# A change to a kernel

A Trainium2 kernel in Tile for eight cores. Each change is traced through the code before it is run; then its result is given, and at the end why.

## The inputs

From the reference program:

~~~python
D_MODEL = 1024
BATCH = 1
SEQ = 512
DEPTH = 2
POOL_WIDTH = D_MODEL // 4
FOURIER_WIDTH = D_MODEL // 4
ATTN_WIDTH = D_MODEL // 2
POOL_WINDOWS = (2, 4, 8, 16)
N_POOL_GROUPS = len(POOL_WINDOWS)
POOL_GROUP_DIM = POOL_WIDTH // N_POOL_GROUPS
N_FOURIER_GROUPS = 4
FOURIER_GROUP_DIM = FOURIER_WIDTH // N_FOURIER_GROUPS
ATTN_HEADS = 4
ATTN_HEAD_DIM = ATTN_WIDTH // (2 * ATTN_HEADS)
ATTN_V_DIM = 2 * ATTN_HEAD_DIM
Q_BLOCK = 128
D_FF = 2816
IN_COLS = POOL_WIDTH + FOURIER_WIDTH + 3 * ATTN_WIDTH
NORM_EPS = 1e-6
kernel_name = "hybrid_pool_fourier_diffattn_macaron_encoder"
_drawn_inputs = setup_float32
def setup_float32(seed: int = 0) -> dict:
    key = jax.random.key(0)
    ks = jax.random.split(key, 24)
    f32 = jnp.float32
    def nrm(k, shape, fan_in):
        return jax.random.normal(k, shape, f32) * (fan_in ** -0.5)
    def gain(k, shape):
        return 1.0 + 0.05 * jax.random.normal(k, shape, f32)
    return {
        "x": jax.random.normal(ks[0], (BATCH, SEQ, D_MODEL), f32),
        "ffn1_norm": gain(ks[1], (DEPTH, D_MODEL)),
        "ffn1_w_gate": nrm(ks[2], (DEPTH, D_MODEL, D_FF), D_MODEL),
        "ffn1_w_up": nrm(ks[3], (DEPTH, D_MODEL, D_FF), D_MODEL),
        "ffn1_w_down": nrm(ks[4], (DEPTH, D_FF, D_MODEL), D_FF),
        "mix_norm": gain(ks[5], (DEPTH, D_MODEL)),
        "w_in": nrm(ks[6], (DEPTH, D_MODEL, IN_COLS), D_MODEL),
        "pool_w": nrm(ks[7], (DEPTH, N_POOL_GROUPS, POOL_GROUP_DIM, POOL_GROUP_DIM), POOL_GROUP_DIM),
        "pool_scale": gain(ks[8], (DEPTH, POOL_WIDTH)),
        "fourier_w": nrm(ks[9], (DEPTH, FOURIER_WIDTH, FOURIER_WIDTH), FOURIER_WIDTH),
        "lam_q1": 0.1 * jax.random.normal(ks[10], (DEPTH, ATTN_HEAD_DIM), f32),
        "lam_k1": 0.1 * jax.random.normal(ks[11], (DEPTH, ATTN_HEAD_DIM), f32),
        "lam_q2": 0.1 * jax.random.normal(ks[12], (DEPTH, ATTN_HEAD_DIM), f32),
        "lam_k2": 0.1 * jax.random.normal(ks[13], (DEPTH, ATTN_HEAD_DIM), f32),
        "attn_head_norm": gain(ks[14], (DEPTH, ATTN_WIDTH)),
        "w_out": nrm(ks[15], (DEPTH, D_MODEL, D_MODEL), D_MODEL),
        "ffn2_norm": gain(ks[16], (DEPTH, D_MODEL)),
        "ffn2_w_gate": nrm(ks[17], (DEPTH, D_MODEL, D_FF), D_MODEL),
        "ffn2_w_up": nrm(ks[18], (DEPTH, D_MODEL, D_FF), D_MODEL),
        "ffn2_w_down": nrm(ks[19], (DEPTH, D_FF, D_MODEL), D_FF),
        "final_norm": gain(ks[20], (D_MODEL,)),
    }
def setup_float32(seed=0):
    import zlib
    import numpy as np
    out = dict(_drawn_inputs(seed))
    spreads = {}
    factors = {'lam_k1': 2.683}
    for name, (base, spread) in spreads.items():
        noise = np.random.default_rng([zlib.crc32(name.encode()), seed]).standard_normal(out[name].shape)
        drawn = base * np.exp(spread * noise) if base else spread * noise
        out[name] = __import__('jax').numpy.asarray(drawn.astype(out[name].dtype))
    for name, factor in factors.items():
        out[name] = (out[name] * factor).astype(out[name].dtype)
    return out
def setup_inputs():
    return {k: jnp.asarray(v).astype(jnp.bfloat16) for k, v in setup_float32(0).items()}
~~~

## The kernel

This version passes the check below. Parts that the changes do not touch are left out, as marked.

~~~python
import math
import ml_dtypes
import numpy as np
import concourse.bass as bass
from concourse import mybir
F32 = mybir.dt.float32
BF = mybir.dt.bfloat16
I32 = mybir.dt.int32
AF = mybir.ActivationFunctionType
OP = mybir.AluOpType
ET = mybir.EngineType
GROUPS = [list(range(8))]
EPS = 1e-6
WINDOWS = (2, 4, 8, 16)
SLOPES = [2.0 ** (-8.0 * (i + 1) / 4) for i in range(4)]
def input_shard_spec():
    s = ("core_a", "core_b", "hbm")
    return {
        "ffn1_w_gate": (None, None, s),
        "ffn1_w_up": (None, None, s),
        "ffn1_w_down": (None, s, None),
        "ffn2_w_gate": (None, None, s),
        "ffn2_w_up": (None, None, s),
        "ffn2_w_down": (None, s, None),
    }
def _bf(a):
    return np.ascontiguousarray(a).astype(ml_dtypes.bfloat16)
def _tables():
    p = np.arange(128)
    eye = np.eye(128)
    ident = _bf(np.concatenate([eye, 0.5 * eye, np.ones((128, 128))], axis=1))
    s = np.arange(512)
    ang = 2 * np.pi * ((s[:, None] * s[None, :]) % 512) / 512
    cs = np.stack([np.cos(ang), -np.sin(ang)], 0) / math.sqrt(512)
    dft = _bf(cs.reshape(2, 4, 128, 512).transpose(2, 0, 1, 3).reshape(128, 4096))
    pool = np.zeros((4, 512, 512))
    for g, w in enumerate(WINDOWS):
        left = w // 2
        right = w - 1 - left
        for t in range(512):
            lo, hi = max(t - left, 0), min(t + right + 1, 512)
            pool[g, lo:hi, t] += 1.0 / (hi - lo)
            pool[g, t, t] -= 1.0
    band = np.zeros((4, 128, 4, 144))
    for k in range(4):
        c0, c1 = max(0, 128 * k - 8), min(512, 128 * k + 136)
        band[:, :, k, : c1 - c0] = pool[:, 128 * k : 128 * k + 128, c0:c1]
    pool = _bf(band.reshape(512, 576))
    c = np.arange(64)
    a2 = 2 * np.pi * ((c[:, None] * c[None, :]) % 64) / 64
    cc, sc = np.cos(a2) / 8.0, np.sin(a2) / 8.0
    csm = np.zeros((2, 64, 64))
    for b in range(2):
        csm[b, :, 0:32] = cc[:, 32 * b : 32 * b + 32]
        csm[b, :, 32:64] = sc[:, 32 * b : 32 * b + 32]
    csm = _bf(csm.reshape(128, 64))
    y = np.arange(1024) - 384
    win = -np.abs(p[:, None] - y[None, :]).astype(np.float32)
    bias = np.concatenate([win * sl for sl in SLOPES], axis=0).astype(np.float32)
    lam = np.zeros((2, 258), np.float32)
    for l in range(2):
        lam[l, l * 128 : (l + 1) * 128] = -1.0
        lam[l, 256] = 0.8 - 0.6 * math.exp(-0.3 * l)
        lam[l, 257] = 1.0
    return ident, dft, pool, csm, bias, lam
def kernel(tc, ins, outs):
    nc = tc.nc
    PE, ACT, DVE, SP = nc.tensor, nc.scalar, nc.vector, nc.sync
    t_id, t_dft, t_pool, t_csm, t_bias, t_lam = [
        nc.inline_tensor(a, name=n)
        for a, n in zip(_tables(), ("c_id", "c_dft", "c_pool", "c_csm", "c_bias", "c_lam"))
    ]
    rank = SP.partition_id()
    arank = ACT.partition_id()
    head, qh = rank // 2, rank % 2
    ahead, aqh = arank // 2, arank % 2
    import contextlib
    with contextlib.ExitStack() as st:
        cpool = st.enter_context(tc.sbuf_pool(name="const", bufs=1))
        wpool = st.enter_context(tc.sbuf_pool(name="work", bufs=2))
        psum = st.enter_context(tc.psum_pool(name="psum", bufs=1))
        st.enter_context(tc.manual_schedule(engines={ET.PE, ET.Activation, ET.DVE, ET.Pool, ET.SP}))
        def big(shape, dt=F32):
            return psum.tile(shape, dt, name="big", tag="big", bufs=4)
        def aux(shape, dt=F32):
            return psum.tile(shape, dt, name="aux", tag="aux", bufs=1)
        def ssum(shape, dt=F32):
            return psum.tile(shape, dt, name="ss", tag="ss", bufs=1)
        def gated(dma, on):
            if on is not None:
                tc.add_manual_dep(
                    dma.ins, on.ins.name,
                    mybir.DependencyInfo(mybir.DependencyClass.Sync, mybir.DependencyReason.DATA),
                    reason="pace",
                )
        x2 = ins["x"][0] if len(ins["x"].shape) == 3 else ins["x"]
        xo = cpool.tile([32, 2, 1024], BF, name="xo")
        ident = cpool.tile([128, 384], BF, name="ident")
        rows0 = cpool.tile([8, 128], BF, name="rows0")
        rows = cpool.tile([60, 128], BF, name="rows")
        dum = cpool.tile([1, 2], F32, name="dum")
        DVE.memset(dum[:], 0.0)
        def warm_table(func):
            ACT.activation(dum[:, 1:2], dum[:, 0:1], func)
        ACT.dma_start(out=ident[:], in_=t_id[:, :])
        SP.dma_start(out=xo[:, 0, :], in_=x2[bass.ds(rank * 32, 32), :])
        ACT.dma_start(out=rows0[:], in_=ins["ffn1_norm"][0].rearrange("(k p) -> k p", p=128))
        SP.dma_start(out=xo[:, 1, :], in_=x2[bass.ds(rank * 32 + 256, 32), :])
        nc.gpsimd.memset(rows[:], 0.0)
        warm_table(AF.Silu)
        I1 = ident[:, 0:128]
        I05 = ident[:, 128:256]
        ONES = ident[:, 256:384]
        def load_rows():
            for i, nm in enumerate(("ffn1_norm", "mix_norm", "ffn2_norm")):
                nc.gpsimd.dma_start(out=rows[i * 16 : i * 16 + 16, :], in_=ins[nm][:, :].rearrange("l (k p) -> (l k) p", p=128))
            nc.gpsimd.dma_start(out=rows[48:56, :], in_=ins["final_norm"][:].rearrange("(k p) -> k p", p=128))
        def load_rows2(on):
            gated(SP.dma_start(out=rows[56:58, :], in_=ins["attn_head_norm"][:, bass.ds(head * 128, 128)]), on)
            gated(SP.dma_start(out=rows[58:60, 0:64], in_=ins["pool_scale"][:, bass.ds(head * 64, 64)]), on)
        wg, wu, wd = {}, {}, {}
        def ffn_loads(l, f):
            wg[l, f] = cpool.tile([128, 8, 352], BF, name=f"wg{l}{f}", tag=f"wg{f}")
            wu[l, f] = cpool.tile([128, 8, 352], BF, name=f"wu{l}{f}", tag=f"wu{f}")
            wd[l, f] = cpool.tile([128, 3, 1024], BF, name=f"wd{l}{f}", tag=f"wd{f}")
            g = ins[f"ffn{f}_w_gate"][l].rearrange("(k p) c -> p k c", p=128)
            u = ins[f"ffn{f}_w_up"][l].rearrange("(k p) c -> p k c", p=128)
            d = ins[f"ffn{f}_w_down"][l]
            out = []
            for k in (0, 4):
                out.append(lambda on, k=k: gated(SP.dma_start(out=wg[l, f][:, k : k + 4, :], in_=g[:, k : k + 4, :]), on))
                out.append(lambda on, k=k: gated(SP.dma_start(out=wu[l, f][:, k : k + 4, :], in_=u[:, k : k + 4, :]), on))
            out.append(lambda on: gated(SP.dma_start(out=wd[l, f][:, 0:2, :], in_=d[0:256, :].rearrange("(k p) c -> p k c", p=128)), on))
            out.append(lambda on: gated(SP.dma_start(out=wd[l, f][0:96, 2, :], in_=d[256:352, :]), on))
            return out
        first = ffn_loads(0, 1)
        for fn in first[:2]:
            fn(None)
        win, woa, wop, wof, fw, pw = {}, {}, {}, {}, {}, {}
        def mix_alloc(l):
            win[l] = cpool.tile([128, 8, 448], BF, name=f"win{l}", tag="win")
            woa[l] = cpool.tile([128, 1024], BF, name=f"woa{l}", tag="woa")
            wop[l] = cpool.tile([64, 1024], BF, name=f"wop{l}", tag="wop")
            wof[l] = cpool.tile([128, 2, 1024], BF, name=f"wof{l}", tag="wof")
            fw[l] = cpool.tile([64, 256], BF, name=f"fw{l}", tag="fw")
            pw[l] = cpool.tile([32, 64], BF, name=f"pw{l}", tag="pw")
        def mix_loads(l):
            mix_alloc(l)
            W = ins["w_in"][l].rearrange("(k p) c -> p k c", p=128)
            WO = ins["w_out"][l]
            out = []
            for o, base, n, mul in ((128, 1024, 128, head), (0, 512, 128, head), (256, 1536, 128, head)):
                out.append(lambda on, o=o, base=base, n=n, mul=mul: gated(
                    SP.dma_start(out=win[l][:, :, o : o + n], in_=W[:, :, bass.ds(mul * n + base, n)]), on))
            def small(on):
                gated(SP.dma_start(out=win[l][:, :, 384:416], in_=W[:, :, bass.ds(rank * 32, 32)]), on)
                gated(SP.dma_start(out=win[l][:, :, 416:448], in_=W[:, :, bass.ds(rank * 32 + 256, 32)]), on)
            out.append(small)
            def wo(on):
                gated(SP.dma_start(out=fw[l][:], in_=ins["fourier_w"][l][bass.ds(head * 64, 64), :]), on)
                gated(SP.dma_start(out=pw[l][:], in_=ins["pool_w"][l].rearrange("g c d -> (g c) d")[bass.ds(rank * 32, 32), :]), on)
                gated(SP.dma_start(out=wof[l][:], in_=WO[256:512, :].rearrange("(k p) c -> p k c", p=128)), on)
            out.append(wo)
            def wo2(on):
                gated(SP.dma_start(out=wop[l][:], in_=WO[bass.ds(head * 64, 64), :]), on)
                gated(SP.dma_start(out=woa[l][:], in_=WO[bass.ds(head * 128 + 512, 128), :]), on)
            out.append(wo2)
            return out
        dft = cpool.tile([128, 2, 4, 512], BF, name="dft")
        pmat = cpool.tile([128, 4, 144], BF, name="pmat")
        csm = cpool.tile([64, 64], BF, name="csm")
        bias = cpool.tile([128, 2, 512], F32, name="bias")
        def ld_small(on):
            gated(SP.dma_start(out=csm[:], in_=t_csm[bass.ds(qh * 64, 64), :]), on)
        def ld_bias(on):
            for h in range(2):
                gated(SP.dma_start(out=bias[:, h, :], in_=t_bias[bass.ds(head * 128, 128), bass.ds((384 - 256 * h) - qh * 128, 512)]), on)
        def ld_dft(on, i):
            gated(SP.dma_start(out=dft[:, i], in_=t_dft[:, i * 2048 : (i + 1) * 2048].rearrange("p (k t) -> p k t", k=4)), on)
        def ld_pool(on):
            gated(SP.dma_start(out=pmat[:], in_=t_pool[bass.ds(head * 128, 128), :].rearrange("p (k t) -> p k t", k=4)), on)
        res = [psum.tile([128, 8, 32], F32, name=f"res{h}", bufs=1) for h in range(2)]
        gcol0 = cpool.tile([128, 8], F32, name="gcol0")
        for h in range(2):
            if h == 1:
                tp0 = ssum([128, 8], BF)
                PE.transpose(tp0[:], rows0[:], I1[0:8, 0:8])
                DVE.tensor_copy(gcol0[:], tp0[:])
            for d in range(8):
                PE.matmul(res[h][:, d, :], xo[:, h, d * 128 : (d + 1) * 128], I1[0:32, 0:32],
                          start=(d == 0), stop=(d == 7), skip_group_check=True)
        gcol = cpool.tile([128, 60], F32, name="gcol")
        def gains():
            tp = aux([128, 60], BF)
            PE.transpose(tp[:], rows[:], I1[0:60, 0:60])
            DVE.tensor_copy(gcol[:], tp[:])
            DVE.tensor_scalar(out=gcol[:, 48:56], in0=tp[:, 48:56], scalar1=0.375, scalar2=None, op0=OP.mult)
        hT = [cpool.tile([128, 8, 8, 32], BF, name=f"hT{h}") for h in range(2)]
        recv = [cpool.tile([128, 8, 256], BF, name=f"recv{h}") for h in range(2)]
        send = [cpool.tile([128, 8, 8, 32], BF, name=f"send{h}") for h in range(2)]
        class Block:
            def __init__(self, outs_):
                self.outs = outs_
                self.cm = tc.collective(replica_groups=GROUPS, shared_outs=outs_, sems=len(outs_))
                self.cc = self.cm.__enter__()
                self.left = len(outs_)
            def fire(self, i, in_ap, **kw):
                sem = self.cc.sems[i]
                inc = self.cc.remote_dma_broadcast_einops(self.outs[i], in_ap, remote_sem=sem, **kw)
                self.cc.wait_inc(sem, inc, acquire=[self.outs[i]])
                self.left -= 1
                if self.left == 0:
                    self.cm.__exit__(None, None, None)
        def keep_warm(n, dst=None):
            t = big([128, 512]) if dst is None else dst
            for _ in range(n):
                PE.matmul(t[:, 0:256], ONES, ident[:, 0:256], start=True, stop=True, skip_group_check=True)
        def flat(t):
            return t.rearrange("p a b c -> p a (b c)")
        def flat4(t):
            return t.rearrange("p a b c -> p (a b c)")
        hTq = [flat4(hT[h][:]).rearrange("p (q r k i) -> p q r k i", q=2, r=8, k=8) for h in range(2)]
        sendq = [[flat4(send[h][:])[:, q * 1024 : (q + 1) * 1024].rearrange("p (s d i) -> p s d i", s=8, d=8) for q in range(2)] for h in range(2)]
        recvq = [[recv[h][:].rearrange("p a b -> p (a b)")[:, q * 1024 : (q + 1) * 1024].rearrange("p (r f) -> p r f", r=8) for q in range(2)] for h in range(2)]
        A2A = dict(rearrange="R p S f -> S p R f")
        AG = dict(repeat="R p f -> S p R f")
        state = {}
        def open_chain(h):
            state["blk"] = Block([recv[h][:], flat(hT[h][:])])
        def fire_a2a(h, i=0):
            state["blk"].fire(i, flat(send[h][:]), **A2A)
        def reduce_in(h, scale_ap):
            def go():
                for r in range(8):
                    PE.matmul(res[h][:].rearrange("p a b -> p (a b)"), scale_ap, recv[h][:, r, :],
                              start=False, stop=(r == 7), skip_group_check=True)
            return go
        def reduce_pre(h, scale_ap):
            box = {}
            def add():
                box["t"] = wpool.tile([128, 4, 256], BF, name="radd", bufs=1)
                DVE.tensor_tensor(out=box["t"][:], in0=recv[h][:, 0:4, :], in1=recv[h][:, 4:8, :], op=OP.add)
            def go():
                for r in range(4):
                    PE.matmul(res[h][:].rearrange("p a b -> p (a b)"), scale_ap, box["t"][:, r, :],
                              start=False, stop=(r == 3), skip_group_check=True)
            return add, go
        def reduce_q(h, q, scale_ap):
            for r in range(8):
                mm = PE.matmul(res[h][:, :, q * 16 : q * 16 + 16], scale_ap, recvq[h][q][:, r, :],
                               start=False, stop=(r == 7), skip_group_check=True)
            return mm
        def rsqrt_steps(src, scale, n, eps=EPS, parts=128, ready=False):
            t = wpool.tile([128, 5, n], F32, name=f"rq{n}")
            v, y, a, b, r = (t[:parts, i] for i in range(5))
            steps = []
            if ready:
                v = src
            else:
                steps.append(lambda: DVE.tensor_scalar(out=v, in0=src, scalar1=scale, scalar2=eps, op0=OP.mult, op1=OP.add))
            steps.append(lambda: DVE.tensor_scalar(out=y.bitcast(I32), in0=v.bitcast(I32), scalar1=-0.5, scalar2=float(0x5F3759DF), op0=OP.mult, op1=OP.add))
            if n == 1:
                steps.append(lambda: DVE.tensor_scalar(out=a, in0=y, scalar1=y, scalar2=v, op0=OP.mult, op1=OP.mult))
            else:
                steps.append(lambda: DVE.tensor_tensor(out=b, in0=y, in1=y, op=OP.mult))
                steps.append(lambda: DVE.tensor_tensor(out=a, in0=b, in1=v, op=OP.mult))
            steps.append(lambda: DVE.scalar_tensor_tensor(out=b, in0=a, scalar=-10.0 / 3.0, in1=a, op0=OP.add, op1=OP.mult))
            steps.append(lambda: DVE.scalar_tensor_tensor(out=r, in0=b, scalar=5.0, in1=y, op0=OP.add, op1=OP.mult))
            return steps, r
        def rsqrt(src, scale, shape, **kw):
            steps, r = rsqrt_steps(src, scale, shape[1], **kw)
            for fn in steps:
                fn()
            return r
        rb = cpool.tile([128, 256], F32, name="rb")
        rbv = rb[:].rearrange("p (r i) -> p r i", r=8)
        def norm_pieces(h, gc, gt=None, idx=1):
            box = {}
            def p1():
                xg = wpool.tile([128, 8, 32], F32, name="xg")
                sq = wpool.tile([128, 8, 32], BF, name="sq")
                ACT.activation(sq[:], res[h][:], AF.Square)
                DVE.tensor_tensor(out=xg[:], in0=res[h][:], in1=(gt or gcol)[:, gc : gc + 8].unsqueeze(2).to_broadcast([128, 8, 32]), op=OP.mult)
                box.update(sq=sq, xg=xg)
            def p2():
                ss = ssum([128, 32])
                for d in range(8):
                    PE.matmul(ss[:], ONES, box["sq"][:, d, :], start=(d == 0), stop=(d == 7))
                rs = rsqrt(ss[:], 1.0 / 1024, [128, 32])
                hh = wpool.tile([128, 8, 32], BF, name="hh")
                DVE.scalar_tensor_tensor(out=hh[:], in0=box["xg"][:], scalar=0.375, in1=rs.unsqueeze(1).to_broadcast([128, 8, 32]), op0=OP.mult, op1=OP.mult)
                state["blk"].fire(idx, hh[:].rearrange("p a b -> p (a b)"), **AG)
            return p1, p2, box
        def gain16(gc):
            return gcol[:, gc : gc + 8].unsqueeze(2).to_broadcast([128, 8, 16])
        def norm_q(h, q, gc, idx):
            box = {}
            r_ = res[h][:, :, q * 16 : q * 16 + 16]
            def p1():
                box["xg"] = wpool.tile([128, 8, 16], F32, name="xg16")
                box["sq"] = wpool.tile([128, 8, 16], BF, name="sq16")
                ACT.activation(box["sq"][:], r_, AF.Square)
                DVE.tensor_tensor(out=box["xg"][:], in0=r_, in1=gain16(gc), op=OP.mult)
            def sums():
                ss = ssum([128, 16])
                for d in range(8):
                    PE.matmul(ss[:], ONES, box["sq"][:, d, :], start=(d == 0), stop=(d == 7))
                steps, rs = rsqrt_steps(ss[:], 1.0 / 1024, 16)
                def last_step():
                    hh = wpool.tile([128, 8, 16], BF, name="hh16")
                    DVE.scalar_tensor_tensor(out=hh[:], in0=box["xg"][:], scalar=0.375, in1=rs.unsqueeze(1).to_broadcast([128, 8, 16]), op0=OP.mult, op1=OP.mult)
                    state["blk"].fire(idx, hh[:].rearrange("p a b -> p (a b)"), **AG)
                return steps + [last_step]
            return p1, sums
        def late_q(h, gc, idx):
            box = {}
            def p1(q):
                xg = wpool.tile([128, 8, 16], BF, name="xgb16")
                DVE.tensor_tensor(out=xg[:], in0=res[h][:, :, q * 16 : q * 16 + 16], in1=gain16(gc), op=OP.mult)
                state["blk"].fire(idx + q, xg[:].rearrange("p a b -> p (a b)"), **AG)
                if q == 1:
                    box["sq"] = wpool.tile([128, 8, 32], BF, name="sq")
                    ACT.activation(box["sq"][:], res[h][:], AF.Square)
            def p2():
                ss = aux([128, 32])
                for d in range(8):
                    PE.matmul(ss[:], ONES, box["sq"][:, d, :], start=(d == 0), stop=(d == 7))
                rs = rsqrt(ss[:], 1.0 / 1024, [128, 32])
                state["blk"].fire(idx + 2, rs, **AG)
            return p1, p2
        def late_norm(h, gc, gt=None, idx=0):
            box = {}
            def p1():
                xg = wpool.tile([128, 8, 32], BF, name="xgb")
                sq = wpool.tile([128, 8, 32], BF, name="sq")
                box["xg"] = DVE.tensor_tensor(out=xg[:], in0=res[h][:], in1=(gt or gcol)[:, gc : gc + 8].unsqueeze(2).to_broadcast([128, 8, 32]), op=OP.mult)
                state["blk"].fire(idx, xg[:].rearrange("p a b -> p (a b)"), **AG)
                ACT.activation(sq[:], res[h][:], AF.Square)
                box["sq"] = sq
            def p2():
                ss = ssum([128, 32])
                for d in range(8):
                    PE.matmul(ss[:], ONES, box["sq"][:, d, :], start=(d == 0), stop=(d == 7))
                rs = rsqrt(ss[:], 1.0 / 1024, [128, 32])
                state["blk"].fire(idx + 1, rs, **AG)
            return p1, p2, box
        ev = {"n": 0}
        def evac(out, in_):
            ev["n"] += 1
            if ev["n"] % 2:
                return DVE.tensor_copy(out, in_)
            return ACT.activation(out, in_, AF.Copy)
        state["blk"] = Block([flat(hT[0][:]), rbv, flat(hT[1][:])])
        p1, p2, box = late_norm(0, 0, gt=gcol0)
        p1()
        p2()
        for fn in first[2:4]:
            fn(box["xg"])
        p1, p2, _ = norm_pieces(1, 0, gt=gcol0, idx=2)
        p1()
        p2()
        keep_warm(5)
        load_rows()
        for fn in first[4:]:
            fn(box["xg"])
        last = {"mm": None}
        def MM(*a, **k):
            last["mm"] = PE.matmul(*a, **k)
            return last["mm"]
        ffn_act = {}
        def ffn_units(l, f, h, late=False, qin=False, qout=False):
            units = []
            act = wpool.tile([128, 3, 256], BF, name="act")
            ffn_act[0] = act
            rhs = (lambda k: hTq[h].rearrange("p q r k i -> p r q k i")[:, :, :, k, :]) if qin else (lambda k: hT[h][:, :, k, :])
            def gate(ft):
                M = 128 if ft < 2 else 96
                box = {}
                def part(which, k0):
                    def go():
                        if "pg" not in box:
                            box["pg"] = big([128, 2, 256])
                        w = (wg if which == 0 else wu)[l, f]
                        for k in range(k0, k0 + 4):
                            MM(box["pg"][:M, which, :], w[:, k, ft * 128 : ft * 128 + M], rhs(k),
                               start=(k == 0 and (which == 0 or not late)), stop=(k == 7), skip_group_check=True)
                        if which == 1 and k0 == 4:
                            sil = wpool.tile([128, 256], BF, name="sil")
                            if late:
                                gu = wpool.tile([128, 2, 256], F32, name="gu")
                                for i in range(2):
                                    DVE.scalar_tensor_tensor(out=gu[:M, i], in0=box["pg"][:M, i, :], scalar=0.375, in1=rb[:M], op0=OP.mult, op1=OP.mult)
                                g_, u_ = gu[:M, 0], gu[:M, 1]
                            else:
                                g_, u_ = box["pg"][:M, 0, :], box["pg"][:M, 1, :]
                            ACT.activation(sil[:M], g_, AF.Silu)
                            DVE.tensor_tensor(out=act[:M, ft, :], in0=sil[:M], in1=u_, op=OP.mult)
                    return go
                if late and ft == 0:
# ... lines 400 to 402 left out
            def down(j, fts):
                def go():
                    if j not in pos:
                        pos[j] = (aux if j == 0 else big)([128, 2, 256])
                    po = pos[j]
                    for i in range(2):
                        d = 2 * j + i
                        for ft in fts:
                            K = 128 if ft < 2 else 96
                            MM(po[:, i, :], wd[l, f][:K, ft, d * 128 : (d + 1) * 128], act[:K, ft, :],
                               start=(ft == 0 and i == 0), stop=(ft == 2 and i == 1), skip_group_check=True)
                    if 2 not in fts:
                        return
                    dst = send[h][:, :, 2 * j : 2 * j + 2, :].rearrange("p s d i -> p d s i")
                    src = po[:].rearrange("p d (s i) -> p d s i", s=8)
                    evac(dst, src)
                return go
            def down_q(q, jj, fts):
                def go():
                    if (q, jj) not in pos:
                        pos[q, jj] = (aux if (q, jj) == (0, 0) else big)([128, 4, 128])
                    pt = pos[q, jj]
                    for i in range(4):
                        d = 4 * jj + i
                        for ft in fts:
                            K = 128 if ft < 2 else 96
                            MM(pt[:, i, :], wd[l, f][:K, ft, d * 128 : (d + 1) * 128],
                               act[:K, ft, :].rearrange("p (s i) -> p s i", s=8)[:, :, q * 16 : q * 16 + 16],
                               start=(ft == 0 and i == 0), stop=(ft == 2 and i == 3), skip_group_check=True)
                    if 2 in fts:
                        evac(sendq[h][q][:, :, 4 * jj : 4 * jj + 4, :].rearrange("p s d i -> p d s i"), pt[:].rearrange("p d (s i) -> p d s i", s=8))
                        if jj == 1:
                            state["blk"].fire(q, flat(sendq[h][q]), **A2A)
                return go
            for ft in range(3):
# ... lines 438 to 445 left out
        def run(units, inserts):
            for i, u in enumerate(units):
                for fn in inserts.get(i, ()):
                    fn()
                u()
            for i in sorted(inserts):
                if i >= len(units):
                    for fn in inserts[i]:
                        fn()
        def paced(loads, positions, inserts):
            for fn, p in zip(loads, positions):
                inserts.setdefault(p, []).append(lambda fn=fn: fn(last["mm"]))
        def chain_inserts(h, sc, gc, at=(5, 7, 9), idx=1):
            p1, p2, _ = norm_pieces(h, gc, idx=idx)
            add, red = reduce_pre(h, sc)
            return {at[0]: [add], at[1]: [red, p1], at[2]: [p2]}
        lamt = cpool.tile([2, 258], F32, name="lamt")
        lv = cpool.tile([2, 4, 64], BF, name="lv")
        nlam = [cpool.tile([128, 1], F32, name=f"nlam{l}") for l in range(2)]
        w2 = [cpool.tile([96, 1024], BF, name=f"w2{l}") for l in range(2)]
        hns = cpool.tile([128, 2], F32, name="hns")
        def lam_setup():
            ACT.dma_start(out=lamt[:], in_=t_lam[:, :])
            for i, nm in enumerate(("lam_q1", "lam_k1", "lam_q2", "lam_k2")):
                ACT.dma_start(out=lv[:, i, :], in_=ins[nm][:, :])
        lsum = cpool.tile([2, 4], F32, name="lsum")
        def lam_exp():
            for i in range(2):
                lp = wpool.tile([2, 64], F32, name="lp")
                DVE.tensor_tensor(out=lp[:], in0=lv[:, 2 * i, :], in1=lv[:, 2 * i + 1, :], op=OP.mult)
                DVE.tensor_reduce(out=lsum[:, i : i + 1], in_=lp[:], axis=mybir.AxisListType.X, op=OP.add)
            ACT.activation(lsum[:, 2:4], lsum[:, 0:2], AF.Exp)
        def lam_fin():
            DVE.tensor_tensor(out=lsum[:, 0:1], in0=lsum[:, 2:3], in1=lsum[:, 3:4], op=OP.subtract)
            DVE.tensor_tensor(out=lsum[:, 1:2], in0=lsum[:, 0:1], in1=lamt[:, 256:257], op=OP.add)
            for l in range(2):
                lam_init = 0.8 - 0.6 * math.exp(-0.3 * l)
                DVE.tensor_scalar(out=hns[:, l : l + 1], in0=gcol[:, 56 + l : 57 + l], scalar1=0.375 * (1.0 - lam_init), scalar2=None, op0=OP.mult)
        def lam_spread():
            for l in range(2):
                pl = big([128, 1])
                PE.matmul(pl[:], lamt[:, l * 128 : (l + 1) * 128], lsum[:, 1:2], start=True, stop=True)
                DVE.tensor_copy(nlam[l][:], pl[:])
        pts = cpool.tile([64, 32], BF, name="pts")
        mts = cpool.tile([128, 2, 64], BF, name="mts")
        def prep_a(l):
            pt = big([64, 32], BF)
            PE.transpose(pt[:], pw[l][:], I1[0:32, 0:32])
            mt = big([128, 2, 64])
            for k in range(2):
                PE.matmul(mt[:, k, :], fw[l][:, k * 128 : (k + 1) * 128], csm[:], start=True, stop=True)
            DVE.tensor_scalar(out=pts[:], in0=pt[:], scalar1=gcol[0:64, 58 + l : 59 + l], scalar2=None, op0=OP.mult)
            DVE.tensor_copy(mts[:], mt[:])
        def prep_b(l, ns):
            for n in ns:
                pg = big([96, 512])
                for k in range(2):
                    PE.matmul(pg[0:64, :], mts[:, k, :], wof[l][:, k, n * 512 : (n + 1) * 512], start=(k == 0), stop=(k == 1))
                PE.matmul(pg[64:96, :], pts[:], wop[l][:, n * 512 : (n + 1) * 512], start=True, stop=True)
                ACT.activation(w2[l][:, n * 512 : (n + 1) * 512], pg[:], AF.Copy)
        kT = cpool.tile([128, 512], BF, name="kT")
        qT = cpool.tile([128, 2, 128], BF, name="qT")
        vu = cpool.tile([128, 4, 192], BF, name="vu")
        zT = cpool.tile([96, 512], BF, name="zT")
        oT = [cpool.tile([128, 128], BF, name=f"oT{h}") for h in range(2)]
        ppid = PE.partition_id()
        def mixer(l, early=()):
# ... lines 513 to 515 left out
            def win_k(h):
                pk = big([128, 256])
                for k in range(8):
                    MM(pk[:], win[l][:, k, 128:256], hT[h][:, :, k, :], start=(k == 0), stop=(k == 7))
                ACT.activation(kT[:, h * 256 : (h + 1) * 256], pk[:], AF.Copy)
            def win_kq(q):
                if q == 0:
                    zb["k"] = big([128, 256])
                pk = zb["k"]
                for k in range(8):
                    MM(pk[:, q * 128 : q * 128 + 128], win[l][:, k, 128:256], hTq[1][:, q, :, k, :], start=(q == 0 and k == 0), stop=(q == 1 and k == 7), skip_group_check=True)
                if q == 1:
                    ACT.activation(kT[:, 256:512].rearrange("p (r q i) -> p q r i", r=8, q=2), pk[:].rearrange("p (q r i) -> p q r i", q=2, r=8), AF.Copy)
            def win_c(h):
                hc = wpool.tile([128, 8, 256], BF, name="hc")
                DVE.tensor_copy(hc[:].rearrange("p k (r i) -> p k r i", r=8), hT[h][:].rearrange("p r k i -> p k r i"))
                hcs[h] = hc
            def win_cq(q):
                if q == 0:
                    hcs[1] = wpool.tile([128, 8, 256], BF, name="hc")
                DVE.tensor_copy(hcs[1][:].rearrange("p k (r q i) -> p k r q i", r=8, q=2)[:, :, :, q, :], hTq[1][:, q].rearrange("p r k i -> p k r i"))
            def win_q(h):
                pq = big([128, 128])
                for k in range(8):
                    if h == 0:
                        rhs = hT[0][:, bass.ds((ppid % 2) * 4, 4), k, :]
                    else:
                        rhs = hTq[1].rearrange("p q r k i -> p r q k i")[:, bass.ds((ppid % 2) * 4, 4), :, k, :]
                    MM(pq[:], win[l][:, k, 0:128], rhs, start=(k == 0), stop=(k == 7))
                ACT.activation(qT[:, h, :], pq[:], AF.Copy, scale=0.125)
            def win_v(h, t, ks=range(8)):
                if t == 0 and ks[0] == 0:
                    zb["v", h] = (ssum if h else big)([128, 2, 192])
                pv = zb["v", h]
                for k in ks:
                    MM(pv[:, t, :], hcs[h][:, k, t * 128 : t * 128 + 128], win[l][:, k, 256:448], start=(k == 0), stop=(k == 7), skip_group_check=True)
            def evac_v(h):
                DVE.tensor_copy(vu[:, 2 * h : 2 * h + 2, :], zb["v", h][:])
            def four(t0, t1, copy=True):
                if "z" not in zb:
                    zb["z"] = aux([96, 512])
# ... lines 557 to 564 left out
            def score(h):
                for j in range(2):
                    s = big([128, 512])
                    MM(s[:], qT[64 * j : 64 * j + 64, h, :], kT[64 * j : 64 * j + 64, :], start=True, stop=True)
                    S[h, j] = s
            def smax(h, j):
                if j == 0:
                    st_[h] = wpool.tile([128, 8], F32, name="stt")
                stt = st_[h]
                sb = wpool.tile([128, 512], F32, name=f"sb{j}")
                DVE.tensor_tensor_reduce(out=sb[:], in0=S[h, j][:], in1=bias[:, h, :], scale=-1.0, scalar=3.0e38,
                                         op0=OP.add, op1=OP.min, accum_out=stt[:, j : j + 1])
                pr[h, j, "sb"] = sb
            def sexp(h, j):
                stt = st_[h]
                sb = pr[h, j, "sb"]
                p = wpool.tile([128, 512], BF, name=f"p{j}")
                ACT.activation(p[:], sb[:], AF.Exp, bias=stt[:, j : j + 1], scale=-1.0, accum_out=stt[:, 2 + j : 3 + j])
                pr[h, j] = p
            def pre_coef(h):
                stt = st_[h]
                return [
                    lambda: DVE.tensor_scalar(out=stt[:, 6:7], in0=stt[:, 2:3], scalar1=nlam[l][:], scalar2=None, op0=OP.mult),
                    lambda: DVE.tensor_scalar(out=stt[:, 7:8], in0=stt[:, 2:3], scalar1=stt[:, 2:3], scalar2=EPS, op0=OP.mult, op1=OP.mult),
                ]
            def coef(h):
                stt = st_[h]
                cd = wpool.tile([128, 128], BF, name="cd")
                pr[h, "d"] = cd
                return [
                    lambda: DVE.reciprocal(stt[:, 4:5], stt[:, 3:4]),
                    lambda: DVE.tensor_scalar(out=cd[:], in0=I1, scalar1=stt[:, 6:7], scalar2=stt[:, 4:5], op0=OP.mult, op1=OP.mult),
                ]
            def ptr(h, j):
                if j == 0:
                    pr[h, "t"] = (aux if h else big)([128, 4, 128])
                for t in range(4):
                    MM(pr[h, "t"][:, t, :], pr[h, j][:, t * 128 : (t + 1) * 128], I1 if j == 0 else pr[h, "d"][:],
                       start=(j == 0 and t == 0), stop=(j == 1 and t == 3), skip_group_check=True)
            def pcopy(h):
                pT = wpool.tile([128, 4, 128], BF, name="pT")
                ACT.activation(pT[:], pr[h, "t"][:], AF.Copy)
                pr[h, "T"] = pT
            def pv(h):
                if h == 0:
                    pr["o"] = ssum([128, 4, 128])
                o = pr["o"][:, h, :]
                for t in range(4):
                    MM(o, pr[h, "T"][:, t, :], vu[:, t, 0:128], start=(t == 0), stop=(t == 3), skip_group_check=True)
            def osq(h):
                sq = wpool.tile([128, 128], F32, name="osq")
                pr[h, "ss"] = wpool.tile([128, 1], F32, name="oss")
                ACT.activation(sq[:], pr["o"][:, h, :], AF.Square, accum_out=pr[h, "ss"][:])
            def onorm(h, fill=(), hold=False):
                stt = st_[h]
                v = wpool.tile([128, 1], F32, name="ov")
                DVE.tensor_scalar(out=v[:], in0=pr[h, "ss"][:], scalar1=1.0 / 128, scalar2=stt[:, 7:8], op0=OP.mult, op1=OP.add)
                steps, rr = rsqrt_steps(v[:], None, 1, ready=True)
                on = wpool.tile([128, 128], BF, name="on")
# ... lines 624 to 632 left out
            def osel(h):
                ot = pr["o"][:, 2 + h, :]
                MM(ot, pr[h, "n"][:], I1, start=True, stop=True, skip_group_check=True)
                ACT.activation(oT[h][:], ot, AF.Copy)
            po = {}
            def wout_lin(h, js):
                for j in js:
                    po[h, j] = big([128, 2, 256])
                    for i in range(2):
                        d = 2 * j + i
                        MM(po[h, j][:, i, :], w2[l][:, d * 128 : (d + 1) * 128], zT[:, h * 256 : (h + 1) * 256],
                           start=(i == 0), stop=False, skip_group_check=True)
            def wout_att(h, js):
                for j in js:
                    for i in range(2):
                        d = 2 * j + i
                        MM(po[h, j][:, i, bass.ds((ppid % 2) * 128, 128)], woa[l][:, d * 128 : (d + 1) * 128], oT[h][:], start=False, stop=(i == 1), skip_group_check=True)
                    (DVE.tensor_copy if j == 3 else ACT.copy)(send[h][:, :, 2 * j : 2 * j + 2, :].rearrange("p s d i -> p d s i"), po[h, j][:].rearrange("p d (s i) -> p d s i", s=8))
            def wout_lin_q(q):
                for jj in range(2):
                    po[q, jj] = big([128, 4, 128])
                    for i in range(4):
                        d = 4 * jj + i
                        MM(po[q, jj][:, i, :], w2[l][:, d * 128 : (d + 1) * 128], zT[:, 0:256].rearrange("p (r q i) -> p q r i", r=8, q=2)[:, q],
                           start=(i == 0), stop=False, skip_group_check=True)
# ... lines 658 to 710 left out
            nxt = ffn_loads(l, 2)
            for fn in nxt:
                fn(last["mm"])
            win_q(1)
            score(0)
# ... lines 716 to 723 left out
            win_v(1, 1)
            state["blk"] = Block([recvq[0][0], recvq[0][1], flat(hTq[0][:, 0]), flat(hTq[0][:, 1]), rbv, recv[1][:], flat(hT[1][:])])
            ptr(0, 0)
            pa, pb = pre_coef(0)
            for fn in [pa] + coef(0) + [pb]:
                fn()
            four(0, 1)
            evac_v(1)
# ... lines 732 to 741 left out
            onorm(0, pre_coef(1) + coef(1))
            keep_warm(12)
            osel(0)
            wout_lin_q(0)
# ... lines 746 to 753 left out
            osq(1)
            p1, p2 = late_q(0, l * 8 + 32, 2)
            idle = pr[1, "t"][:].rearrange("p a b -> p (a b)")
            reduce_q(0, 0, I1)
            p1(0)
            onorm(1, hold=True)
            wout_lin(1, (2, 3))
            reduce_q(0, 1, I1)
            p1(1)
            pr[1, "last"]()
            keep_warm(8, idle)
            osel(1)
            p2()
            wout_att(1, range(4))
            warm_table(AF.Silu)
            fire_a2a(1, 5)
        lam_setup()
        outg = cpool.tile([32, 8, 1024], BF, name="outg")
        def open_quarters(outs_):
            state["blk"] = Block([recvq[1][0], recvq[1][1]] + outs_)
        for l in range(2):
            ins_ = {}
            if l == 0:
                ml = mix_loads(0)
                paced(ml[:4] + [load_rows2], (0, 1, 2, 3, 4), ins_)
            else:
                ins_ = chain_inserts(1, I05, l * 8)
                paced(ml[3:], (2, 2, 3), ins_)
            ins_.setdefault(12, []).append(lambda: open_chain(0))
            run(ffn_units(l, 1, 0, late=(l == 0)), ins_)
            fire_a2a(0)
            ins_ = {5: [gains]} if l == 0 else {}
            for k, v in chain_inserts(0, I05, l * 8 + 16).items():
                ins_.setdefault(k, []).extend(v)
            early = []
            if l == 0:
                paced([ml[4], ml[5], ld_small], (2, 3, 3), ins_)
                early = [ld_bias, lambda on: ld_dft(on, 0), lambda on: ld_dft(on, 1), ld_pool]
            ins_.setdefault(12, []).append(lambda: open_quarters([flat(hTq[1][:, 0]), flat(hTq[1][:, 1])]))
            run(ffn_units(l, 1, 1, qout=True), ins_)
            mixer(l, early)
            ins_ = chain_inserts(1, I1, l * 8 + 32, idx=6, at=(6, 8, 10))
            if l == 0:
                ins_[12] = [lambda: open_chain(0)]
                nx1 = ffn_loads(1, 1)
                paced(nx1[:4], (2, 3, 4, 5), ins_)
            else:
                def open_last():
                    state["blk"] = Block([recv[0][:], outg[:]])
                ins_[12] = [open_last]
            run(ffn_units(l, 2, 0, late=True, qin=True), ins_)
            fire_a2a(0)
            if l == 0:
                ins_ = chain_inserts(0, I05, 8)
                ml = mix_loads(1)
                paced(nx1[4:] + ml[:3], (2, 2, 3, 3, 13), ins_)
                ins_.setdefault(12, []).append(lambda: open_chain(1))
                run(ffn_units(l, 2, 1), ins_)
                fire_a2a(1)
        o2 = outs[0][0] if len(outs[0].shape) == 3 else outs[0]
        outd = [cpool.tile([32, 8, 512], BF, name=f"outd{q}") for q in range(2)]
        def fin_a(h, t0, n):
            sq = wpool.tile([128, 8, n], BF, name=f"fsq{n}")
            xg = wpool.tile([128, 8, n], BF, name=f"fxg{n}")
            r_ = res[h][:, :, t0 : t0 + n]
            ACT.activation(sq[:], r_, AF.Square)
            DVE.tensor_tensor(out=xg[:], in0=r_, in1=gcol[:, 48:56].unsqueeze(2).to_broadcast([128, 8, n]), op=OP.mult)
            return sq, xg
        def fin_b1(sq, xg, n):
            ss = ssum([n, 1])
            for d in range(8):
                PE.matmul(ss[:], sq[:, d, :], ONES[:, 0:1], start=(d == 0), stop=(d == 7))
            tf = [big([n, 5, 128], BF), big([n, 3, 128], BF)]
            for d in range(8):
                PE.transpose(tf[d // 5][:, d % 5, :], xg[:, d, :], I1)
            return tf, ss
        def fin_b2(ss, n):
            return rsqrt(ss[:], 1.0 / 1024, [n, 1], parts=n)
        def fin_b3(tf, rs2, n):
            ho = wpool.tile([n, 1024], BF, name=f"ho{n}", bufs=1 if n == 32 else 2)
            ACT.activation(ho[:, 640:1024], tf[1][:].rearrange("p a b -> p (a b)"), AF.Copy, scale=rs2)
            dv = DVE.tensor_scalar(out=ho[:, 0:640], in0=tf[0][:].rearrange("p a b -> p (a b)"), scalar1=rs2, scalar2=None, op0=OP.mult)
            return ho, dv
        fbox = {}
        def fin_0a():
            reduce_in(0, I05)()
            fbox["a"] = fin_a(0, 0, 32)
        def fin_0():
            tf, ss = fin_b1(*fbox["a"], 32)
            ho, _ = fin_b3(tf, fin_b2(ss, 32), 32)
            state["blk"].fire(1, ho[:], **AG)
        run(ffn_units(1, 2, 1, qout=True), {6: [fin_0a], 8: [fin_0], 12: [lambda: open_quarters([outd[0][:], outd[1][:]])]})
        for q in range(2):
            mm = reduce_q(1, q, I05)
        gated(SP.dma_start(out=o2[0:256, :].rearrange("(r i) d -> i r d", r=8), in_=outg[:]), mm)
        sq, xg = fin_a(1, 0, 32)
        ss = ssum([32, 1])
        for d in range(8):
            PE.matmul(ss[:], sq[:, d, :], ONES[:, 0:1], start=(d == 0), stop=(d == 7))
        tf = [big([32, 4, 128], BF) for _ in range(2)]
        for d in range(8):
            PE.transpose(tf[d // 4][:, d % 4, :], xg[:, d, :], I1)
        rs = fin_b2(ss, 32)
        for q in range(2):
            hd = wpool.tile([32, 512], BF, name="hd")
            src = tf[q][:].rearrange("p a b -> p (a b)")
            if q == 0:
                DVE.tensor_scalar(out=hd[:], in0=src, scalar1=rs, scalar2=None, op0=OP.mult)
            else:
                ACT.activation(hd[:], src, AF.Copy, scale=rs)
            state["blk"].fire(2 + q, hd[:], **AG)
        for q in range(2):
            SP.dma_start(out=o2[256:512, q * 512 : (q + 1) * 512].rearrange("(r i) d -> i r d", r=8), in_=outd[q][:])
~~~

## The check

Each version is built for the chip and then run in the instruction-level simulator with its race detector on. The run must end, and the outputs must be finite and agree with the reference within bounds. A version can fail by a data race, a semaphore race, a deadlock, NaN or inf, wrong values, a read of memory that it has not written, or a refusal by the build. The simulator fills memory that was never written with NaN and refuses most reads of bytes that still belong to an earlier tile. Tile gives a tile its slot at its first write; tiles of one tag take their slots in the order in which the code first writes them, while other ready work may be reordered; a deadlock over slots is found when the kernel is built. The race detector takes semaphore waits and drains, with what follows from them, as order. Queue order serves between TensorE's matmuls and transposes, except in the row-tile case below; on another engine it does not order a compute instruction's write after an earlier compute instruction's read, whatever the distance. It also counts as data races, when nothing orders them, two engines on one PSUM bank and 32-partition quadrant, reads included; two matmuls from different row tiles of one tiling mode into one bank and quadrant; and two Pool instructions in which different Q7 cores both read or both write the same 16 partitions, the cores being counted from each operand's start partition. A wait on an engine's compute instruction covers its earlier compute instructions. Most reads of SBUF or PSUM bytes last written under another tensor's name are refused, padding included.

## Change 1, to the kernel above

~~~diff
--- before.py
+++ after.py
@@ -70,10 +70,6 @@
         nc.inline_tensor(a, name=n)
         for a, n in zip(_tables(), ("c_id", "c_dft", "c_pool", "c_csm", "c_bias", "c_lam"))
     ]
-    rank = SP.partition_id()
-    arank = ACT.partition_id()
-    head, qh = rank // 2, rank % 2
-    ahead, aqh = arank // 2, arank % 2
     import contextlib
     with contextlib.ExitStack() as st:
         cpool = st.enter_context(tc.sbuf_pool(name="const", bufs=1))
@@ -102,10 +98,18 @@
         DVE.memset(dum[:], 0.0)
         def warm_table(func):
             ACT.activation(dum[:, 1:2], dum[:, 0:1], func)
+        xa = wpool.tile([128, 8, 256], BF, name="hc")
+        xav = xa[:].rearrange("p a b -> p (a b)").rearrange("p (t d) -> p t d", t=2)
+        wz = cpool.tile([128, 256], BF, name="wz")
+        DVE.memset(wz[:], 0.0)
+        ones32 = cpool.tile([128, 128], F32, name="ones32")
+        nc.gpsimd.memset(ones32[:], 1.0)
+        for t in range(2):
+            SP.dma_start(out=xav[:, t, :], in_=x2[t * 128 : t * 128 + 128, :])
         ACT.dma_start(out=ident[:], in_=t_id[:, :])
-        SP.dma_start(out=xo[:, 0, :], in_=x2[bass.ds(rank * 32, 32), :])
         ACT.dma_start(out=rows0[:], in_=ins["ffn1_norm"][0].rearrange("(k p) -> k p", p=128))
-        SP.dma_start(out=xo[:, 1, :], in_=x2[bass.ds(rank * 32 + 256, 32), :])
+        rank = SP.partition_id()
+        head, qh = rank // 2, rank % 2
         nc.gpsimd.memset(rows[:], 0.0)
         warm_table(AF.Silu)
         I1 = ident[:, 0:128]
@@ -134,7 +138,16 @@
             out.append(lambda on: gated(SP.dma_start(out=wd[l, f][0:96, 2, :], in_=d[256:352, :]), on))
             return out
         first = ffn_loads(0, 1)
-        for fn in first[:2]:
+        g_ = ins["ffn1_w_gate"][0].rearrange("(k p) c -> p k c", p=128)
+        u_ = ins["ffn1_w_up"][0].rearrange("(k p) c -> p k c", p=128)
+        for k in (0, 4):
+            SP.dma_start(out=wg[0, 1][:, k : k + 4, 0:256], in_=g_[:, k : k + 4, 0:256])
+            SP.dma_start(out=wu[0, 1][:, k : k + 4, 0:256], in_=u_[:, k : k + 4, 0:256])
+        for h in range(2):
+            SP.dma_start(out=xo[:, h, :], in_=x2[bass.ds(rank * 32 + 256 * h, 32), :])
+        SP.dma_start(out=wg[0, 1][:, :, 256:352], in_=g_[:, :, 256:352])
+        SP.dma_start(out=wu[0, 1][:, :, 256:352], in_=u_[:, :, 256:352])
+        for fn in first[4:]:
             fn(None)
         win, woa, wop, wof, fw, pw = {}, {}, {}, {}, {}, {}
         def mix_alloc(l):
@@ -181,14 +194,11 @@
             gated(SP.dma_start(out=pmat[:], in_=t_pool[bass.ds(head * 128, 128), :].rearrange("p (k t) -> p k t", k=4)), on)
         res = [psum.tile([128, 8, 32], F32, name=f"res{h}", bufs=1) for h in range(2)]
         gcol0 = cpool.tile([128, 8], F32, name="gcol0")
-        for h in range(2):
-            if h == 1:
-                tp0 = ssum([128, 8], BF)
-                PE.transpose(tp0[:], rows0[:], I1[0:8, 0:8])
-                DVE.tensor_copy(gcol0[:], tp0[:])
-            for d in range(8):
-                PE.matmul(res[h][:, d, :], xo[:, h, d * 128 : (d + 1) * 128], I1[0:32, 0:32],
-                          start=(d == 0), stop=(d == 7), skip_group_check=True)
+        def res_init():
+            for h in range(2):
+                for d in range(8):
+                    PE.matmul(res[h][:, d, :], xo[:, h, d * 128 : (d + 1) * 128], I1[0:32, 0:32],
+                              start=(d == 0), stop=(d == 7), skip_group_check=True)
         gcol = cpool.tile([128, 60], F32, name="gcol")
         def gains():
             tp = aux([128, 60], BF)
@@ -350,19 +360,40 @@
             if ev["n"] % 2:
                 return DVE.tensor_copy(out, in_)
             return ACT.activation(out, in_, AF.Copy)
-        state["blk"] = Block([flat(hT[0][:]), rbv, flat(hT[1][:])])
-        p1, p2, box = late_norm(0, 0, gt=gcol0)
-        p1()
-        p2()
-        for fn in first[2:4]:
-            fn(box["xg"])
-        p1, p2, _ = norm_pieces(1, 0, gt=gcol0, idx=2)
-        p1()
-        p2()
-        keep_warm(5)
+        state["blk"] = Block([flat(hT[1][:])])
+        wt = big([128, 512])
+        for _ in range(10):
+            PE.matmul(wt[:, 0:256], wz[:, 0:128], wz[:], start=True, stop=True, skip_group_check=True)
+        tp0 = ssum([128, 8], BF)
+        PE.transpose(tp0[:], rows0[:], I1[0:8, 0:8])
+        DVE.tensor_copy(gcol0[:], tp0[:])
+        xss = cpool.tile([128, 2], F32, name="xss")
+        xsq = wpool.tile([128, 1024], BF, name="radd", bufs=1)
+        ACT.activation(xsq[:], xav[:, 0, :], AF.Square, accum_out=xss[:, 0:1])
+        for t in range(2):
+            for kk in range(2):
+                xt = big([128, 4, 128], BF)
+                for k in range(4):
+                    PE.transpose(xt[:, k, :], xav[:, t, (4 * kk + k) * 128 : (4 * kk + k + 1) * 128], I1)
+                dst = hT[0][:, 4 * t : 4 * t + 4, 4 * kk : 4 * kk + 4, :]
+                if t == 0:
+                    DVE.tensor_tensor(out=dst.rearrange("p r k i -> p k r i"), in0=xt[:].rearrange("p k (r i) -> p k r i", r=4),
+                                      in1=gcol0[:, 4 * kk : 4 * kk + 4].unsqueeze(2).unsqueeze(3).to_broadcast([128, 4, 4, 32]), op=OP.mult)
+                else:
+                    for k in range(4):
+                        ACT.activation(dst[:, :, k, :], xt[:, k, :].rearrange("p (r i) -> p r i", r=4), AF.Copy, scale=gcol0[:, 4 * kk + k : 4 * kk + k + 1])
+        xsq2 = wpool.tile([128, 1024], BF, name="radd", bufs=1)
+        DVE.tensor_tensor_reduce(out=xsq2[:], in0=xav[:, 1, :], in1=xav[:, 1, :], scale=1.0, scalar=0.0, op0=OP.mult, op1=OP.add, accum_out=xss[:, 1:2])
+        xr = rsqrt(xss[:], 1.0 / 1024, [128, 2])
+        xdg = wpool.tile([128, 2, 128], F32, name="xg")
+        for t in range(2):
+            DVE.tensor_scalar(out=xdg[:, t, :], in0=I1, scalar1=xr[:, t : t + 1], scalar2=None, op0=OP.mult)
+        def first_scales():
+            prb = aux([128, 256])
+            PE.matmul(prb[:], ones32[:], xdg[:].rearrange("p a b -> p (a b)"), start=True, stop=True)
+            ACT.activation(rb[:], prb[:], AF.Copy)
+        chain_b = norm_pieces(1, 0, gt=gcol0, idx=0)
         load_rows()
-        for fn in first[4:]:
-            fn(box["xg"])
         last = {"mm": None}
         def MM(*a, **k):
             last["mm"] = PE.matmul(*a, **k)
@@ -778,8 +809,12 @@
                 paced(ml[:4] + [load_rows2], (0, 1, 2, 3, 4), ins_)
             else:
                 ins_ = chain_inserts(1, I05, l * 8)
-                paced(ml[3:], (2, 2, 3), ins_)
+                paced(ml[2:], (2, 2, 3, 3), ins_)
             ins_.setdefault(12, []).append(lambda: open_chain(0))
+            if l == 0:
+                ins_[3] = [first_scales] + ins_.get(3, [])
+                ins_[5] = [res_init, chain_b[0]]
+                ins_[7] = [chain_b[1]]
             run(ffn_units(l, 1, 0, late=(l == 0)), ins_)
             fire_a2a(0)
             ins_ = {5: [gains]} if l == 0 else {}
@@ -806,7 +841,7 @@
             if l == 0:
                 ins_ = chain_inserts(0, I05, 8)
                 ml = mix_loads(1)
-                paced(nx1[4:] + ml[:3], (2, 2, 3, 3, 13), ins_)
+                paced(nx1[4:] + ml[:2], (2, 2, 3, 3), ins_)
                 ins_.setdefault(12, []).append(lambda: open_chain(1))
                 run(ffn_units(l, 2, 1), ins_)
                 fire_a2a(1)
~~~

### Trace

1. Hunks in order.
 - Hunk 1 removes `rank`, `arank`, `head`, `qh`, `ahead`, `aqh` at the top.
 - Hunk 2 adds `xa` (work tag `hc`), `wz`, `ones32`, two x loads, and defines `rank`, `head`, `qh` later on SP.
 - Hunk 3 replaces the first `wg`/`wu` loads by column splits, moves the `xo` loads, and issues `first[4:]` ungated.
 - Hunk 4 wraps the `res` init in `res_init` and moves `tp0`.
 - Hunk 5 replaces the gathered half 0 by local transposes into `hT[0]` and a local `rb`. It touches tags `big`, `ss`, `aux`, `radd`, `xg`, `rq2`. The first block shrinks to `hT[1]`.
 - Hunk 6 adds inserts 3, 5 and 7 for l=0 and uses `ml[2:]` for l=1.
 - Hunk 7 cuts `ml[:3]` to `ml[:2]`.

2. Names. Is `rank` read before its new definition? The printed readers are the `xo` loads in hunk 3 and closures called later, so no. `ahead`, `aqh` and `arank` have no printed reader; all offset loads printed go through SP with `head`, `qh` or `rank`, and PE uses `ppid`. Some lines of the mixer are left out and cannot be checked. `g_`, `u_` at kernel level are shadowed inside `go`, where they are assigned first.

3. First weights. Columns 0:256 come for k 0..3 and 4..7 of both tensors, then 256:352 for all k. Together that is [128, 8, 352], complete. ft=0 reads 0:128, ft=1 128:256, ft=2 256:352, all written under `wg[0,1]`/`wu[0,1]`. `first[4:]` holds two entries, both of `wd`. `first[2:4]` is dropped because the direct loads cover it.

4. Local half 0. `xav[:, t, :]` receives rows t*128..t*128+127, 1024 wide, so 2x1024 = 8x256 elements, fully written. For t=0, kk=0, k=0..3: transpose of columns k*128.. gives feature on partition, token on the free axis. `dst` is `hT[0][:, 0:4, 0:4, :]`, seen as p k r i, with `xt` split as (r i), r=4, i=32. So token 32r+i goes to [r, i], matching the old gather where core r held rows 32r. For t=1, kk=1 it writes r 4..7, k 4..7, scale `gcol0[:, 4+k]`. The four (t, kk) pairs fill all 8x8x32. The value is x*gain in bf16, as `late_norm` had sent.
 Legality: bf16 transposes write 128 even elements from 256-byte offsets; the Trainium skill on PSUM says such aligned pairs land at their own addresses. DVE takes one PSUM input and an SBUF gain with three free dims. ACT reads PSUM and writes SBUF.

5. Bank slots. `big` has 4 slots: `wt` takes one, three `xt` the next, and the fourth `xt` needs `wt` released. `wt` has only PE writers, finished earlier in PE order. Later gates reuse slots as DVE and ACT drain the `xt` tiles; neither waits on a gate for that. `tp0` in `ss` is read by DVE before `chain_b[1]` writes its `ss`. Eight banks remain: 4 big, aux, ss, two res. No growth there.

6. Does `radd`, with one buffer, close a cycle? `xsq` is written by ACT alone, near the head of its queue and dependent only on the x DMA. `xsq2` on DVE waits for that. DVE before it holds `gcol0` and two multiplies that need PE transposes of t=0; those need x, ident and free slots. ACT's t=1 copies need PE and `gcol0`, not `xsq2`. The next `radd` in the following FFN waits on `xsq2`, already done. The graph is acyclic.

7. The row scale. `xss` column 0 comes from ACT's accumulator, column 1 from `tensor_tensor_reduce` with scale 1, multiply then add. The accumulator is F32 though the elementwise out is bf16. Is this refused as low-precision accumulation? The accumulating operand is fp32, and the ACT exponential writes a bf16 `p` with an fp32 accumulator in the same way; the DVE form with a bf16 out is not seen elsewhere, so a small doubt stays. In `smax` the scale acts before the reduction, consistent with a plain sum here.
 `rsqrt` with n=2 takes the tensor_tensor branch on [128,2]; `xr[:, t:t+1]` is [128,1]. `xdg` is the diagonal of `xr`, and `ones32` transposed times it gives row m, column t*128+j equal to `xr[j, t]`. That is token order, as `rbv` (r i) had. The 8/3 factor is still undone by 0.375 in `gu`. `ones32` is memset by Pool over all 128x128 before any read; fp32 operands to PE match `lam_spread`.

8. Is `rb` written before `gu` reads it? `first_scales` runs before unit 3. The unit list of ft=0 in late mode is left out. `part` has four (which, k0) pairs, and late mode drops the start flag on `which == 1`, which fits four interleaved units with (1, 4) as index 3; then the write is traced before the read. Were it fewer units, the read would meet unwritten bytes, but no printed line shows that. The `aux` tile `prb` precedes `down(0)`, which needs `act` and so comes later. PE waits on `xdg` from DVE, whose queue holds nothing needing unit 3 before it.

9. `res_init` and `chain_b`. `xo` is filled by two SP loads. At insert 5, `res[0]` and `res[1]` are started; the earliest readers are `chain_b[0]` right after, and the reduce of `res[0]` in the next FFN. All of these start flags precede accumulation. K=32 stays on row tile 0, and Tile orders ACT and DVE on the `res[1]` bank. `xg`: `xdg` has 1024 bytes, as has `xg`; two slots, and `xdg`'s reader at insert 3 precedes `chain_b`.

10. The collective. `Block([flat(hT[1])])` has one out; `chain_b[1]` at insert 7 fires idx 0 and `left` reaches 0, so the block exits before `open_chain(0)` at 12 replaces `state["blk"]`. The next block lists `hT[0]`, whose local writers and PE readers are traced earlier, so the ready signal depends on them; peers cannot overwrite it first. `rbv` reappears only in the mixer's block, after `gu` reads. `hT[1]` is read by the second FFN after its wait. No second semaphore serves one slot.

11. Paced loads. At l=0, inserts 0..4 hold five loads; insert 3 prepends `first_scales`, and 5 and 7 were empty. At the end of l=0: `nx1[4:]` has 2 and `ml[:2]` 2, against 4 positions. At l=1: `ml[2:]` has 4 entries against (2,2,3,3). All six loads occur once, before the mixer reads `win`. The `zip` truncates nothing.

12. Space. Additions are `wz` 512, `ones32` 512, `xss` 8 and `rq2` 80 bytes plus padding, about 1.2 KiB; printed const tiles are near 140 KiB and the printed work tags add roughly 45 KiB. That is well under about 208 KiB.

13. Weighing. No fault follows from a printed line. The riskiest new access is the read of `rb` by `gu`; `ins_[3] = [first_scales] + ...` places its write before the last ft=0 part. Smaller doubts are the DVE reduce with a bf16 out and the removed ACT names in unseen lines. The forecast is that the version should pass.

Verdict before the run: it passes the check (chance of passing: 83 in 100).

### Result

The version passed the check.

## Why change 1 passed

A near version read memory that it had not written, or went out of bounds:

~~~text
concourse.bass_interp.WorkerFailure: Worker process crashed during simulation: 1 (exit code 1), 2 (exit code 1), 3 (exit code 1), 4 (exit code 1), 5 (exit code 1), 6 (exit code 1), 7 (exit code 1), 8 (exit code 1)
Worker 1 raised RuntimeError: Attempt to read data for sbuf tensor rb_151 (id: 29) accessed memory that's uninitialized
(The other workers' errors are in this exception's `raised`, and on stderr.)
~~~

From that version to this one:

~~~diff
--- before.py
+++ after.py
@@ -813,5 +813,5 @@
             ins_.setdefault(12, []).append(lambda: open_chain(0))
             if l == 0:
-                ins_[4] = [first_scales] + ins_.get(4, [])
+                ins_[3] = [first_scales] + ins_.get(3, [])
                 ins_[5] = [res_init, chain_b[0]]
                 ins_[7] = [chain_b[1]]
~~~

The easiest place to break is `rb`. The old kernel received `rbv` through its first `Block`; the new `Block([flat(hT[1][:])])` omits it, so the only writer of `rb` for layer 0's first late FFN is `ACT.activation(rb[:], prb[:], AF.Copy)` in `first_scales`, which runs as an insert between that FFN's units. The reader is the `gu` product, `in1=rb[:M]`, issued when `which == 1 and k0 == 4`.

`run` calls the inserts of index i just before unit i. `ins_[3] = [first_scales] + ins_.get(3, [])` therefore writes `rb` before unit 3. The near version used `ins_[4]`, and every worker crashed; the printed error reads "sbuf tensor rb_151 ... accessed memory that's uninitialized". The reader thus comes before insert 4. Since insert 3 passes, it is in unit 3, the last of four parts of ft=0.

The rule comes from the check: most reads of memory never written are refused, and the `gu` product's read of `rb` is one of them. Tile can order the read only behind a write that the code has already issued. The data fit too: `xdg` is a diagonal of `xr`, and all-ones `ones32` spreads it over the partitions in token order, which is what the gather delivered.

On a chip. No chip run of this version is shown, and a pass in the simulator leaves that open.

The trace in hindsight. The forecast was right. Step 8 decided it: it placed the `rb` write before the unit at index 3 and said that with fewer units the read would meet unwritten bytes. Step 8's count of four units rested on left-out lines, inferred from the start flag on `which == 1`; the two runs together confirm it. Step 2 left open unseen readers of `ahead`, `aqh` and `arank`, and step 7 the `tensor_tensor_reduce` with bf16 out and fp32 accumulator; the pass settles both for the checker. Step 12's space estimate recounts well below 208 KiB.

To carry over. When a buffer that a collective used to fill is instead computed locally by an inserted function, find the unit that first reads it and check that the insert index is no later than that unit's, since inserts of index i run before unit i.
